# Moving the sample value expansion and the HGRN sample-state decay from the vector engine to the GPSIMD queue, and placing the output gate later in the vector engine's group

A Trainium2 kernel in raw Bass, reviewed for correctness before it was run.

## The reference

~~~python
import functools
import jax, jax.numpy as jnp
from jax import lax
import numpy as np
D_MODEL = 1024
BATCH = 1
SEQ = 512
DEPTH = 2
DEC_BATCH = 8
DEC_SEQ = 4
PAST_LEN = 4096
PAGE_SIZE = 128
MIX_WIDTH = D_MODEL
HG_HEADS = 4
HG_DK = MIX_WIDTH // 2 // HG_HEADS
HG_DV = HG_DK
RT_HEADS = 4
RT_DK = MIX_WIDTH // 2 // RT_HEADS
RT_DV = RT_DK
HG_W = HG_HEADS * HG_DK
RT_W = RT_HEADS * RT_DK
PROJ_COLS = 4 * HG_W + 4 * RT_W
SPLITS = [HG_W, 2 * HG_W, 3 * HG_W, 4 * HG_W, 4 * HG_W + RT_W, 4 * HG_W + 2 * RT_W, 4 * HG_W + 3 * RT_W]
N_META = 16
CHUNK = 64
CONV_W = 3
D_FF = 2816
ROPE_BASE = 10000.0
LN_EPS = 1e-5
F_EPS = 1e-6
ALPHA = (2 * DEPTH) ** 0.25
BETA = (8 * DEPTH) ** -0.25
kernel_name = 'hymba_hgrn2_retention_convffn_step'
def layer_norm(x, g, b):
    xf = x.astype(jnp.float32)
    mu = jnp.mean(xf, -1, keepdims=True)
    var = jnp.mean(jnp.square(xf - mu), -1, keepdims=True)
    return ((xf - mu) * lax.rsqrt(var + LN_EPS) * g + b).astype(x.dtype)
def head_rms_norm(o):
    return o * lax.rsqrt(jnp.mean(jnp.square(o), -1, keepdims=True) + LN_EPS)
def head_group_norm(o):
    mu = jnp.mean(o, -1, keepdims=True)
    var = jnp.mean(jnp.square(o - mu), -1, keepdims=True)
    return (o - mu) * lax.rsqrt(var + LN_EPS)
def rotary(x, pos):
    half = x.shape[-1] // 2
    inv = ROPE_BASE ** (-jnp.arange(half, dtype=jnp.float32) / half)
    ang = pos.astype(jnp.float32)[:, None] * inv[None, :]
    cos = jnp.cos(ang)[None, :, None, :]
    sin = jnp.sin(ang)[None, :, None, :]
    x1, x2 = x[..., :half], x[..., half:]
    return jnp.concatenate([x1 * cos - x2 * sin, x1 * sin + x2 * cos], -1)
def hgrn2_block(s0, q, k, v, log_f):
    c = q.shape[1]
    b = jnp.cumsum(log_f, axis=1)
    causal = jnp.tril(jnp.ones((c, c), bool))[None, :, :, None, None]
    diff = jnp.where(causal, b[:, :, None] - b[:, None, :], 0.0)
    decay = jnp.where(causal, jnp.exp(diff), 0.0)
    scores = jnp.einsum('bthk,btshk,bshk->bhts', q, decay, k)
    o = jnp.einsum('bhts,bshv->bthv', scores, v) + jnp.einsum('bthk,bhkv->bthv', q * jnp.exp(b), s0)
    b_last = b[:, -1]
    s_new = jnp.exp(b_last)[..., None] * s0 + jnp.einsum('bshk,bshv->bhkv', k * jnp.exp(b_last[:, None] - b), v)
    return s_new, o
def retention_block(s0, q, k, v):
    c = q.shape[1]
    log_gamma = jnp.log1p(-jnp.exp2(-5.0 - jnp.arange(RT_HEADS, dtype=jnp.float32)))
    idx = jnp.arange(c, dtype=jnp.float32)
    rel = idx[:, None] - idx[None, :]
    mask = (rel >= 0)[None]
    decay = jnp.where(mask, jnp.exp(jnp.where(mask, rel[None] * log_gamma[:, None, None], 0.0)), 0.0)
    scores = jnp.einsum('bthk,bshk->bhts', q, k) * decay[None]
    q_dec = jnp.exp((idx + 1.0)[:, None] * log_gamma[None, :])
    o = jnp.einsum('bhts,bshv->bthv', scores, v) + jnp.einsum('bthk,bhkv->bthv', q, s0) * q_dec[None, :, :, None]
    k_dec = jnp.exp((c - 1.0 - idx)[:, None] * log_gamma[None, :])
    s_new = jnp.exp(c * log_gamma)[None, :, None, None] * s0 + jnp.einsum('bshk,bshv->bhkv', k * k_dec[None, :, :, None], v)
    return s_new, o
def mix_sequence(block_fn, s0, arrays, lead):
    s, o_lead = block_fn(s0, *(a[:, :lead] for a in arrays))
    rest = tuple(a[:, lead:] for a in arrays)
    n_blocks = rest[0].shape[1] // CHUNK
    if n_blocks == 0:
        return s, o_lead
    def to_blocks(a):
        return jnp.swapaxes(a.reshape(a.shape[0], n_blocks, CHUNK, *a.shape[2:]), 0, 1)
    s, o_rest = lax.scan(lambda st, xs: block_fn(st, *xs), s, tuple(to_blocks(a) for a in rest))
    o_rest = jnp.swapaxes(o_rest, 0, 1).reshape(o_lead.shape[0], n_blocks * CHUNK, *o_lead.shape[2:])
    return s, jnp.concatenate([o_lead, o_rest], axis=1)
def token_mixer(x, pos, s_hg, s_rt, lead, lb, w_in, hg_norm_g, rt_gn_g, rt_gn_b, w_o):
    bsz, t, _ = x.shape
    f32 = jnp.float32
    proj = jnp.einsum('btd,dc->btc', x, w_in).astype(f32)
    hq, hf, hv, hg, rq, rk, rv, rg = jnp.split(proj, SPLITS, axis=-1)
    def heads(a, h):
        return a.reshape(bsz, t, h, -1)
    f_gate = lb + (1.0 - lb) * jax.nn.sigmoid(hf)
    log_f = jnp.log(jnp.maximum(f_gate, F_EPS))
    k_hg = (1.0 - lb) * jax.nn.sigmoid(-hf)
    s_hg, o_hg = mix_sequence(hgrn2_block, s_hg.astype(f32),
                              (heads(jax.nn.silu(hq), HG_HEADS), heads(k_hg, HG_HEADS),
                               heads(hv, HG_HEADS), heads(log_f, HG_HEADS)), lead)
    o_hg = head_rms_norm(o_hg).reshape(bsz, t, HG_W) * hg_norm_g * jax.nn.silu(hg)
    q_r = rotary(heads(rq, RT_HEADS), pos)
    k_r = rotary(heads(rk, RT_HEADS), pos) * (RT_DK ** -0.5)
    s_rt, o_rt = mix_sequence(retention_block, s_rt.astype(f32), (q_r, k_r, heads(rv, RT_HEADS)), lead)
    o_rt = (head_group_norm(o_rt).reshape(bsz, t, RT_W) * rt_gn_g + rt_gn_b) * jax.nn.silu(rg)
    o = jnp.concatenate([o_hg, o_rt], axis=-1).astype(x.dtype)
    return jnp.einsum('btc,cd->btd', o, w_o), s_hg, s_rt
def conv_ffn(x, conv_buf, w_a, w_b, conv_w, conv_b, w_down):
    a = jnp.einsum('btd,df->btf', x, w_a)
    g = jnp.einsum('btd,df->btf', x, w_b)
    t = a.shape[1]
    a_ext = jnp.concatenate([conv_buf.astype(a.dtype), a], axis=1)
    conv = conv_b + sum(conv_w[j] * a_ext[:, j:j + t] for j in range(CONV_W))
    h = jax.nn.gelu(conv) * g
    return jnp.einsum('btf,fd->btd', h, w_down), a_ext[:, -(CONV_W - 1):]
def trunk(x, pos, lead, s_hg, s_rt, s_conv, lb_all, w_in, hg_norm_g, rt_gn_g, rt_gn_b, w_o,
          ln1_g, ln1_b, w_a, w_b, conv_w, conv_b, w_down, ln2_g, ln2_b):
    new_hg, new_rt, new_conv = [], [], []
    for l in range(DEPTH):
        mix, h_state, r_state = token_mixer(x, pos, s_hg[l], s_rt[l], lead, lb_all[l], w_in[l],
                                            hg_norm_g[l], rt_gn_g[l], rt_gn_b[l], w_o[l])
        x = layer_norm(ALPHA * x + mix, ln1_g[l], ln1_b[l])
        ffn, c_state = conv_ffn(x, s_conv[l], w_a[l], w_b[l], conv_w[l], conv_b[l], w_down[l])
        x = layer_norm(ALPHA * x + ffn, ln2_g[l], ln2_b[l])
        new_hg.append(h_state)
        new_rt.append(r_state)
        new_conv.append(c_state)
    return x, jnp.stack(new_hg), jnp.stack(new_rt), jnp.stack(new_conv)
def setup_inputs(seed: int = 0) -> dict:
    key = jax.random.key(seed)
    ks = jax.random.split(key, 24)
    f32 = jnp.float32
    def nrm(k, shape, s):
        return jax.random.normal(k, shape, f32) * s
    col_scale = jnp.concatenate([jnp.ones((2 * HG_W,), f32), jnp.full((HG_W,), BETA, f32), jnp.ones((HG_W,), f32),
                                 jnp.ones((2 * RT_W,), f32), jnp.full((RT_W,), BETA, f32), jnp.ones((RT_W,), f32)])
    return {
        'x_prompt': nrm(ks[0], (BATCH, SEQ, D_MODEL), 1.0),
        'x_sample': nrm(ks[1], (DEC_BATCH, DEC_SEQ, D_MODEL), 1.0),
        'state_hgrn': nrm(ks[2], (DEPTH, DEC_BATCH, HG_HEADS, HG_DK, HG_DV), 0.5),
        'state_ret': nrm(ks[3], (DEPTH, DEC_BATCH, RT_HEADS, RT_DK, RT_DV), 1.0),
        'state_conv': nrm(ks[4], (DEPTH, DEC_BATCH, CONV_W - 1, D_FF), 1.0),
        'meta_tokens': nrm(ks[5], (N_META, D_MODEL), 1.0),
        'emb_ln_g': 1.0 + nrm(ks[6], (D_MODEL,), 0.02),
        'emb_ln_b': nrm(ks[7], (D_MODEL,), 0.02),
        'lb_logits': nrm(ks[8], (DEPTH, HG_W), 0.5),
        'w_in': nrm(ks[9], (DEPTH, D_MODEL, PROJ_COLS), D_MODEL ** -0.5) * col_scale,
        'hg_norm_g': 1.0 + nrm(ks[10], (DEPTH, HG_W), 0.02),
        'rt_gn_g': 1.0 + nrm(ks[11], (DEPTH, RT_W), 0.02),
        'rt_gn_b': nrm(ks[12], (DEPTH, RT_W), 0.02),
        'w_o': nrm(ks[13], (DEPTH, MIX_WIDTH, D_MODEL), MIX_WIDTH ** -0.5 * BETA),
        'ln1_g': 1.0 + nrm(ks[14], (DEPTH, D_MODEL), 0.02),
        'ln1_b': nrm(ks[15], (DEPTH, D_MODEL), 0.02),
        'w_a': nrm(ks[16], (DEPTH, D_MODEL, D_FF), D_MODEL ** -0.5),
        'w_b': nrm(ks[17], (DEPTH, D_MODEL, D_FF), D_MODEL ** -0.5),
        'conv_w': nrm(ks[18], (DEPTH, CONV_W, D_FF), CONV_W ** -0.5),
        'conv_b': nrm(ks[19], (DEPTH, D_FF), 0.02),
        'w_down': nrm(ks[20], (DEPTH, D_FF, D_MODEL), D_FF ** -0.5 * BETA),
        'ln2_g': 1.0 + nrm(ks[21], (DEPTH, D_MODEL), 0.02),
        'ln2_b': nrm(ks[22], (DEPTH, D_MODEL), 0.02),
    }
def reference(x_prompt, x_sample, state_hgrn, state_ret, state_conv, meta_tokens, emb_ln_g, emb_ln_b,
              lb_logits, w_in, hg_norm_g, rt_gn_g, rt_gn_b, w_o, ln1_g, ln1_b, w_a, w_b, conv_w, conv_b,
              w_down, ln2_g, ln2_b):
    sm = jax.nn.softmax(lb_logits.astype(jnp.float32), axis=0)
    lb_all = jnp.cumsum(sm, axis=0) - sm[0:1]
    weights = (lb_all, w_in, hg_norm_g, rt_gn_g, rt_gn_b, w_o, ln1_g, ln1_b,
               w_a, w_b, conv_w, conv_b, w_down, ln2_g, ln2_b)
    bsz, seq = x_prompt.shape[0], x_prompt.shape[1]
    meta = jnp.broadcast_to(meta_tokens.astype(x_prompt.dtype)[None], (bsz, N_META, D_MODEL))
    xp = layer_norm(jnp.concatenate([meta, x_prompt], axis=1), emb_ln_g, emb_ln_b)
    pos_p = jnp.arange(N_META + seq, dtype=jnp.int32)
    zero_hg = jnp.zeros((DEPTH, bsz, HG_HEADS, HG_DK, HG_DV), jnp.float32)
    zero_rt = jnp.zeros((DEPTH, bsz, RT_HEADS, RT_DK, RT_DV), jnp.float32)
    zero_conv = jnp.zeros((DEPTH, bsz, CONV_W - 1, D_FF), x_prompt.dtype)
    yp, hg_p, rt_p, conv_p = trunk(xp, pos_p, N_META, zero_hg, zero_rt, zero_conv, *weights)
    y_prompt = yp[:, N_META:]
    xs = layer_norm(x_sample, emb_ln_g, emb_ln_b)
    pos_s = PAST_LEN + jnp.arange(x_sample.shape[1], dtype=jnp.int32)
    y_sample, hg_s, rt_s, conv_s = trunk(xs, pos_s, x_sample.shape[1], state_hgrn, state_ret, state_conv, *weights)
    return (y_prompt, y_sample, hg_p, hg_s, rt_p, rt_s, conv_p, conv_s)
_drawn_inputs = setup_inputs
def setup_inputs(seed=0):
    import zlib
    import numpy as np
    out = dict(_drawn_inputs(seed))
    spreads = {}
    factors = {'hg_norm_g': 8.0, 'rt_gn_g': 8.0, 'rt_gn_b': 8.0, 'conv_b': 8.0}
    for name, (base, spread) in spreads.items():
        noise = np.random.default_rng([zlib.crc32(name.encode()), seed]).standard_normal(out[name].shape)
        drawn = base * np.exp(spread * noise) if base else spread * noise
        out[name] = __import__('jax').numpy.asarray(drawn.astype(out[name].dtype))
    for name, factor in factors.items():
        out[name] = (out[name] * factor).astype(out[name].dtype)
    return out
~~~

## The kernel before

This version passed the check below.

Parts that the change does not touch are left out, as marked.

~~~python
from contextlib import ExitStack
import concourse.bass as bass
import numpy as np
from concourse import mybir
F32 = mybir.dt.float32
F16 = mybir.dt.float16
ALU = mybir.AluOpType
ACT = mybir.ActivationFunctionType
P = 128
D_MODEL = 1024
DEPTH = 2
SEQ = 512
N_META = 16
DEC_BATCH = 8
DEC_SEQ = 4
PAST_LEN = 4096
HEADS = 4
D_FF = 2816
CONV_W = 3
LN_EPS = 1e-5
LOG_F_MIN = float(np.log(1e-6))
ALPHA = (2 * DEPTH) ** 0.25
TP = N_META + SEQ
TS = DEC_BATCH * DEC_SEQ
T = TP + TS
HALF = T // 2
KT = D_MODEL // P
FT = D_FF // P
KD = FT // 2
UNIT = KT * 2 * P
UNIT_D = KD * P
W_SCALE = 64.0
INV_W = 1.0 / W_SCALE
C = 96
CHUNKS = [(t, min(C, TP - t)) for t in range(0, TP, C)]
NC = len(CHUNKS)
LEVELS = (48, 24, 12, 6)
A = 6
AT = 2
SPLIT = 3 * C
REST = T - SPLIT
CLAMP = -44.0
TT5 = 5
R5 = T - 4 * P
TAIL = TP - 4 * P
RT_COLS = [TP - P * i for i in range(TT5)]
RT_OFF = [sum(RT_COLS[:i]) for i in range(TT5)]
U_P, U_O, U_F, U_D = 16, 4, 22, 16
SLOT_UNITS = (U_P + U_O + U_F + U_D) // 2
TILES = 32 + 8 + 2 * FT + 8
ACC_TILES = TILES // 2
O_TILE, F_TILE, D_TILE = 32, 40, 40 + 2 * FT
SCR_START = (11, 6, 5)
SCR_LN = (2, 1, 1)
SCR_HG = (17, 9, 8)
SCR_RT = (13, 7, 6)
SCR_CIN = (1, 1, 0)
SCR_COUT = (6, 3, 3)
SCR_LAYER = tuple(2 * a + HEADS * (b + c) + d + e for a, b, c, d, e in zip(SCR_LN, SCR_HG, SCR_RT, SCR_CIN, SCR_COUT))
OT_LAYER = 2 + HEADS + 2 * HEADS
# ... lines 61 to 71 left out
def const_tables():
# ... lines 73 to 89 left out
    pos = np.concatenate([np.arange(TP), np.tile(PAST_LEN + np.arange(DEC_SEQ), DEC_BATCH)]).astype(np.float32)
# ... lines 91 to 127 left out
def hybrid_decoder_step(nc, x_prompt, x_sample, state_hgrn, state_ret, state_conv, meta_tokens, emb_ln_g, emb_ln_b,
# ... lines 129 to 147 left out
    SEQS = DEC_BATCH * HEADS
    with ExitStack() as ctx:
        def sb(name, shape, dt=F32):
            return ctx.enter_context(nc.sbuf_tensor(name, shape, dt))
        def sem(name):
            return ctx.enter_context(nc.semaphore(name))
        tab = sb("tab", [P, n_const])
        X = sb("X", [P, KT, T])
        XH, XL = sb("XH", [P, KT, T], F16), sb("XL", [P, KT, T], F16)
        OHL = sb("OHL", [P, 2 * KT, T], F16)
        OH, OL = OHL[:, 0:KT, :], OHL[:, KT:2 * KT, :]
        stage = sb("stage", [P, 2, UNIT])
        WH, WL = sb("WH", [P, 2, UNIT], F16), sb("WL", [P, 2, UNIT], F16)
        shared = sb("shared", [P, FT * T])
        HHL = shared[:, :].bitcast(F16).rearrange("p (k t) -> p k t", k=2 * FT)
        HH, HL = HHL[:, 0:FT, :], HHL[:, FT:2 * FT, :]
        Z = sb("Z", [P, len(LEVELS), TP])
        DK, DQ = sb("DK", [P, TP]), sb("DQ", [P, TP])
# ... lines 166 to 171 left out
        KTOK, VTOK, SC = part(NC * P), part(NC * P), part(NC * P)
        KVTOK = shared[:, 0:2 * NC * P].rearrange("p (n c) -> p n c", n=2)
        S0, SN = part(DEC_BATCH * P), part(DEC_BATCH * P)
        PTR = part(RT_OFF[-1] + TAIL)
        SQ, R, TO = part(T), part(T), part(T)
        assert at[0] <= FT * T - D_FF
        CIN = shared[0:2 * DEC_BATCH, FT * T - D_FF:FT * T]
        CSO = OHL[:, :, :].rearrange("p k t -> p (k t)").bitcast(F32)[0:2 + 2 * DEC_BATCH, 0:D_FF]
        XT = shared[:, 0:TT5 * D_MODEL].rearrange("p (i d) -> p i d", i=TT5)
        S0b, SNb = (t.rearrange("p (b v) -> p b v", b=DEC_BATCH) for t in (S0, SN))
        S1, S2, SQT, MU, MSQ, VAR, RSTD, MR = B, Q, E, T1, T2, T3, QS, QD
        AX, CX = (T1, T2), (T3, Fb)
        VX = sb("VX", [TS, DEC_BATCH, P])
        KVTS = sb("KVTS", [TS, 2, P])
        PTS = sb("PTS", [C, TP])
        PTSS = sb("PTSS", [TS, TS])
        RSB = sb("RSB", [P, P])
        KVS = sb("KVS", [P, TS])
        EN = sb("EN", [P, TS])
        AS = sb("AS", [P, DEC_BATCH, CONV_W - 1 + DEC_SEQ])
        CST = sb("CST", [P, FT, 2 * DEC_BATCH])
        CSB = sb("CSB", [P, FT, 2 + 2 * DEC_BATCH])
# ... lines 194 to 198 left out
        LBT, OMLB = sb("LBT", [P, DEPTH * HEADS]), sb("OMLB", [P, DEPTH * HEADS])
        LE = sb("LE", [P, 6, HEADS])
# ... lines 201 to 207 left out
        ACC = ctx.enter_context(nc.psum_tensor("ACC", [P, 2, 2, 512], F32))
        OT = ctx.enter_context(nc.psum_tensor("OT", [P, 2, 512], F32))
        SCR = ctx.enter_context(nc.psum_tensor("SCR", [P, 2, 512], F32))
# ... lines 211 to 222 left out
        y_ready, sq_ready, sq_used, sums_ready = sem("y_ready"), sem("sq_ready"), sem("sq_used"), sem("sums_ready")
        mu_ready, var_ready, rstd_ready, mr_ready = sem("mu_ready"), sem("var_ready"), sem("rstd_ready"), sem("mr_ready")
        ln_mul, ln_sub, ln_out, x_ready = sem("ln_mul"), sem("ln_sub"), sem("ln_out"), sem("x_ready")
        f_ready, lnf_parts, f2_ready, k_ready = sem("f_ready"), sem("lnf_parts"), sem("f2_ready"), sem("k_ready")
        q_clamped, q_sig, diff_ready, exps_ready = sem("q_clamped"), sem("q_sig"), sem("diff_ready"), sem("exps_ready")
        ew_ready, v_ready, g_raw, g_clamped, g_sig, g_ready = (
            sem(n) for n in ("ew_ready", "v_ready", "g_raw", "g_clamped", "g_sig", "g_ready"))
        tok_ready, vx_ready, pts_ready, states_ready = sem("tok_ready"), sem("vx_ready"), sem("pts_ready"), sem("states_ready")
        decays_used = sem("decays_used")
        e_ready = sem("e_ready")
        sn_ready, s0_in, sn_stored, fin_stored, fin_ready = (
            sem("sn_ready"), sem("s0_in"), sem("sn_stored"), sem("fin_stored"), sem("fin_ready"))
        o_copied, oc_ready, hsq_ready, hr_ready = sem("o_copied"), sem("oc_ready"), sem("hsq_ready"), sem("hr_ready")
        to_ready, oh_ready, ol_ready = sem("to_ready"), sem("oh_ready"), sem("ol_ready")
        cin_in, cst_ready, a_ready, conv_ready, gelu_ready = (
            sem("cin_in"), sem("cst_ready"), sem("a_ready"), sem("conv_ready"), sem("gelu_ready"))
        ht_ready, hh_ready, h_ready, cso_ready, cso_stored = (
            sem("ht_ready"), sem("hh_ready"), sem("h_ready"), sem("cso_ready"), sem("cso_stored"))
        out_ready, out_stored = sem("out_ready"), sem("out_stored")
# ... lines 242 to 253 left out
        def scr_cout(l):
            s = scr_ln1(l)
            return Scratch((s.full, *s.bank), SCR_LN)
        def bcast(ap, n):
            return ap.unsqueeze(2).to_broadcast([ap.shape[0], ap.shape[1], n])
        def level_halves(n, src=None):
# ... lines 260 to 264 left out
        def _(sp):
# ... lines 266 to 272 left out
            def load(s, j, halves_):
                sp.wait_ge(w_lo[s], 1 + j)
                for dst, src in halves_:
                    sp.dma_start(dst, src).then_inc(stage_full[s], 16)
# ... lines 277 to 307 left out
        def _(pool):
            for n, counter in enumerate((fin_stored, sn_stored, cso_stored)):
                pool.dma_start(unread[0:1, n:n + 1], consts[0:1, 0:1]).then_inc(counter, 16)
            nc.gpsimd.memset(PTS[:, :], 0.0).then_inc(pts_zero, 1)
            def move(ready, out, src, done):
                pool.wait_ge(params_ready, 1)
                pool.wait_ge(*ready)
                pool.dma_start(out, src).then_inc(done, 16)
            def norm_middle(n):
                pool.wait_ge(mr_ready, n + 1)
                for m in range(KT):
                    pool.wait_ge(ln_mul, n * KT + m + 1)
                    nc.gpsimd.tensor_tensor(X[:, m, :], X[:, m, :], MR[:, 0:T], ALU.subtract).then_inc(ln_sub, 1)
            def head_states(l, p, kind, s0_v, sn_v, fin_v, fin_src):
                hh = l * 2 * HEADS + kind * HEADS + p
                ot_done = l * OT_LAYER + 1 + (p if kind == 0 else HEADS + 2 * p)
                move((ot_full, ot_done), S0b, s0_v[ds(l * SEQS + p, DEC_BATCH, HEADS)].rearrange("b k v -> k b v"), s0_in)
                move((fin_ready, hh + 1), fin_v[ds((l * HEADS + p) * P, P), :], fin_src, fin_stored)
                move((sn_ready, hh + 1), sn_v[ds(l * SEQS + p, DEC_BATCH, HEADS)].rearrange("b k v -> k b v"), SNb, sn_stored)
            with pool.Fori(0, DEPTH) as l:
                norm_middle(2 * l)
                move((acc_full, 1 + l * TILES), CIN, cin_v[ds(l * 2 * DEC_BATCH, 2 * DEC_BATCH), :], cin_in)
                with pool.Fori(0, HEADS) as p:
                    head_states(l, p, 0, s0_hg_v, sn_hg_v, fin_hg_v, SC[:, (NC - 1) * P:NC * P])
                with pool.Fori(0, HEADS) as p:
                    head_states(l, p, 1, s0_rt_v, sn_rt_v, fin_rt_v, RSB[:, :])
                norm_middle(2 * l + 1)
                move((cso_ready, l + 1), cp_v[ds(l * 2, 2), :], CSO[0:2, :], cso_stored)
                move((cso_ready, l + 1), cs_v[ds(l * 2 * DEC_BATCH, 2 * DEC_BATCH), :], CSO[2:18, :], cso_stored)
            norm_middle(2 * DEPTH)
            pool.wait_ge(fin_stored, 16 + 16 * DEPTH * 2 * HEADS)
            pool.wait_ge(sn_stored, 16 + 16 * DEPTH * 2 * HEADS)
            pool.wait_ge(cso_stored, 16 + 32 * DEPTH)
        @block.tensor
        def _(pe):
# ... lines 343 to 361 left out
            def norm_stats(n, ot, scr):
                pe.wait_ge(sums_ready, n + 1)
                pe.wait_ge(ot_read, 1 + ot)
                for h in range(2):
                    last = mm(OT[:, h, 0:HALF], ones_ln, S1[:, h * HALF:(h + 1) * HALF], start=True, stop=True)
# ... lines 367 to 371 left out
            def products(acc, s, width, col, wk, xh, xl, xk, n, first, final, wait_k=None, between=()):
                for k in range(n):
                    for step in between[k] if between else ():
                        step()
                    if wait_k is not None:
                        pe.wait_ge(wait_k[0], wait_k[1] + k)
                    for w, x in ((WH, xh), (WH, xl), (WL, xh)):
# ... lines 379 to 384 left out
            def gemm_tile(l, j, s, c, half_tile, xh, xl, wait_k=None, between=()):
                if c == 0:
                    pe.wait_ge(w_lo[s], 1 + j + 1)
                pe.wait_ge(acc_read[c], 1 + l * ACC_TILES + half_tile)
                products(c, s, 2 * P, c * P, lambda k: k, xh, xl, 0, KT, True, True, wait_k, between).then_inc(acc_full, 1)
            def job(scr, bank):
                _, free = scr.job(bank)
                pe.wait_ge(scr_read[bank], free)
            def hg_steps(l, p, scr, slots):
# ... lines 394 to 432 left out
                def state_steps(n):
                    if n == 0:
                        pe.wait_ge(tok_ready, hh + 1)
                    job(scr, 1 - n)
                    for c in range(4 * n, min(4 * n + 4, NC)):
# ... lines 438 to 441 left out
                def output(c):
                    if c == 0:
                        pe.wait_ge(pts_ready, hh + 1)
                        pe.wait_ge(states_ready, l * HEADS + p + 1)
                        pe.wait_ge(s0_in, 16 * (hh + 1))
                        pe.wait_ge(ot_read, 1 + l * OT_LAYER + 1 + p)
                    t, w = CHUNKS[c]
                    o = OT[:, c // 3, (c % 3) * C:(c % 3) * C + w]
# ... lines 450 to 467 left out
            def sample_steps(hh, scr, n, bank):
                if n == 0:
                    pe.wait_ge(vx_ready, hh + 1)
                job(scr, bank)
                mm(SCR[:, bank, :], KVTS[:, 0, :], VX[:, 4 * n:4 * n + 4, :].rearrange("p b v -> p (b v)"),
# ... lines 473 to 481 left out
            def rt_steps(l, p, scr):
# ... lines 483 to 513 left out
                def output(h):
                    if h == 0:
                        pe.wait_ge(pts_ready, hh + 1)
                        pe.wait_ge(s0_in, 16 * (hh + 1))
                        pe.wait_ge(ot_read, 1 + l * OT_LAYER + 1 + HEADS + 2 * p)
                    a, b = ((0, SPLIT), (SPLIT, TP))[h]
                    tiles = [i for i in range(TT5) if i * P < b]
# ... lines 521 to 533 left out
                def variance():
                    pe.wait_ge(hsq_ready, hh + 1)
                    pe.wait_ge(ot_read, 1 + l * OT_LAYER + 2 + HEADS + 2 * p)
                    mm(OT[:, 0, 0:SPLIT], ones_h, SQ[:, 0:SPLIT], start=True, stop=True)
                    mm(OT[:, 1, 0:REST], ones_h, SQ[:, SPLIT:T], start=True, stop=True).then_inc(ot_full, 1)
# ... lines 539 to 546 left out
                return steps
            def group(l, g, steps=()):
                j = l * SLOT_UNITS + g
                for n in range(4):
# ... lines 551 to 553 left out
            def conv_states(l):
# ... lines 555 to 558 left out
                last.then_inc(scr_full, 1)
            def output_projection(l, steps):
                j = l * SLOT_UNITS + 8
                pe.wait_ge(w_lo[0], 1 + j + 1)
                for c in range(2):
                    pe.wait_ge(acc_read[c], 1 + l * ACC_TILES + O_TILE // 2)
                    products(c, 0, 2 * P, c * P, lambda k: k, OH, OL, 0, KT - 1, True, False,
                             (ol_ready, l * 2 * HEADS + 1) if c == 0 else None,
# ... lines 567 to 571 left out
                for c in range(2):
                    products(c, 0, 2 * P, c * P, lambda k: KT - 1, OH, OL, KT - 1, 1, False, True,
                             (ol_ready, (l + 1) * 2 * HEADS)).then_inc(acc_full, 1)
                for n in range(2, 8):
                    gemm_tile(l, j + n // 4, n // 2 % 2, n % 2, O_TILE // 2 + n // 2, OH, OL)
            transpose_params()
            transpose_x(Scratch((1, 1, 0)))
            with pe.Fori(0, DEPTH) as l:
# ... lines 580 to 601 left out
                with pe.Fori(0, KT // 2) as q:
                    for c in range(2):
                        j = l * SLOT_UNITS + 21 + 2 * q + c
                        pe.wait_ge(acc_read[c], 1 + l * ACC_TILES + D_TILE // 2 + q)
                        for s in range(2):
                            pe.wait_ge(w_lo[s], 1 + j + 1)
                            products(c, s, P, 0, lambda k: k, HH, HL, s * KD, KD, s == 0, s == 1,
                                     (h_ready, 1 + l * FT + s * KD + 1) if c == 0 else None
                                     ).then_inc(acc_full if s == 1 else half_used, 1)
            norm_stats(2 * DEPTH, DEPTH * OT_LAYER, Scratch(base(DEPTH)))
            scr = Scratch(base(DEPTH), SCR_LN)
# ... lines 613 to 622 left out
        def _(act):
# ... lines 624 to 642 left out
            def squares(n, m, y):
                act.wait_ge(y_ready, y)
                act.wait_ge(sq_used, 1 + n * KT + m)
                src = X[:, m, :] if isinstance(m, int) else X[:, ds(m, 1), :].rearrange("p o t -> p (o t)")
                f(SQT[:, 0:T], src, ACT.Square).then_inc(sq_ready, 1)
            def norm_apply(n, ot, last=False):
                act.wait_ge(ot_full, ot + 1)
                src = OT[:, :, 0:HALF]
                f(halves(MU[:, 0:T]), src, ACT.Copy)
                f(halves(MSQ[:, 0:T]), src, ACT.Square).then_inc(ot_read, 1)
                act.drain().then_inc(mu_ready, 1)
                act.wait_ge(var_ready, n + 1)
# ... lines 655 to 669 left out
            def read_acc(buf, c, tile, done):
                act.wait_ge(acc_full, 1 + tile + 1)
                f(halves(buf[:, 0:T]), ACC[:, c, :, 0:HALF], ACT.Copy, scale=INV_W).then_inc(acc_read[c], 1)
                if done is not None:
                    act.drain().then_inc(done, 1)
# ... lines 675 to 688 left out
                f(EN[:, :], B[:, TP:T], ACT.Exp, scale=-1.0)
                for n in range(len(LEVELS)):
                    for z, sign in zip(level_halves(n), (-1.0, 1.0)):
                        f(z, z, ACT.Exp, scale=sign)
                f(DQ[:, :], DK[:, :], ACT.Exp)
                f(DK[:, :], DK[:, :], ACT.Exp, scale=-1.0).then_inc(exps_ready, 1)
            def hg_query(l, p):
                act.wait_ge(q_clamped, l * HEADS + p + 1)
                sigmoid(T1, T, q_sig)
                act.wait_ge(decays_used, 1 + l * 2 * HEADS + p)
                f(E[:, 0:T], B[:, 0:T], ACT.Exp).then_inc(e_ready, 1)
            def out_gate(hh):
                act.wait_ge(g_clamped, hh + 1)
                sigmoid(R, T, g_sig)
            def hg_a(l, p, scr):
                for bank, dst in ((1, KTOK), (0, VTOK)):
                    full, _ = scr.job(bank)
                    act.wait_ge(scr_full, full)
                    f(dst[0:C, 0:4 * P], SCR[0:C, bank, :], ACT.Copy).then_inc(scr_read[bank], 1)
# ... lines 708 to 715 left out
                act.wait_ge(scr_full, full)
                f(KVTS[:, :, :], SCR[0:TS, 0, 0:2 * P].rearrange("p (n v) -> p n v", n=2), ACT.Copy).then_inc(scr_read[0], 1)
                act.drain().then_inc(tok_ready, 1)
            def hg_c(l, p):
                act.wait_ge(ot_full, l * OT_LAYER + 2 + p)
# ... lines 721 to 725 left out
            eps_h = tab[:, eps_at + 5:eps_at + 6]
            def hg_d(l, p, scr):
                hh = l * 2 * HEADS + p
                act.wait_ge(g_ready, hh + 1)
# ... lines 730 to 745 left out
            def rt_a(l, p, scr):
# ... lines 747 to 759 left out
                f(KVTS[:, 0, :], SCR[0:TS, 0, 2 * P:3 * P], ACT.Copy, scale=tab[0:TS, ds(cols["k_dec_s"][0] + p, 1)])
                f(KVTS[:, 1, :], SCR[0:TS, 0, 3 * P:4 * P], ACT.Copy).then_inc(scr_read[0], 1)
                act.drain().then_inc(tok_ready, 1)
                for bank in (1, 0, 1, 0, 1):
                    scr.job(bank)
            def rt_b(l, p, scr):
# ... lines 766 to 772 left out
                f(SQ[:, 0:SPLIT], OT[:, 0, 0:SPLIT], ACT.Copy)
                f(SQ[:, SPLIT:T], OT[:, 1, 0:REST], ACT.Copy).then_inc(ot_read, 1)
                act.drain().then_inc(o_copied, 1)
            def rt_c(l, p):
                act.wait_ge(oc_ready, l * HEADS + p + 1)
                f(SQ[:, :], TO[:, :], ACT.Square).then_inc(hsq_ready, 1)
            def rt_d(l, p):
# ... lines 780 to 782 left out
                f(R[:, 0:SPLIT], OT[:, 0, 0:SPLIT], ACT.Ln, bias=eps_h)
                f(R[:, SPLIT:T], OT[:, 1, 0:REST], ACT.Ln, bias=eps_h).then_inc(ot_read, 1)
                act.drain()
                f(R[:, :], R[:, :], ACT.Exp, scale=-0.5).then_inc(hr_ready, 1)
                high_output(HEADS + p, hh)
            def rt_stages(l, p):
                s = scr_rt(l, p)
                return (lambda: rt_a(l, p, s)), (lambda: rt_b(l, p, s)), None, (lambda: rt_c(l, p)), (lambda: rt_d(l, p))
            def group(l, g, head, kind, stages=(None,) * 5):
                a, b, squares_, c, d = stages
                j, tile = l * SLOT_UNITS + g, l * TILES + 4 * g
# ... lines 794 to 828 left out
            with act.Fori(0, DEPTH) as l:
# ... lines 830 to 854 left out
                nc.scalar.preload_act_table(ACT.Gelu_apprx_tanh)
                act.wait_ge(sn_stored, 16 + (l + 1) * 2 * HEADS * 16)
                act.wait_ge(fin_stored, 16 + (l + 1) * 2 * HEADS * 16)
                with act.Fori(0, FT // 2) as i:
                    n0 = l * FT + 2 * i
                    split_hi(1, l * SLOT_UNITS + 10 + i, (acc_full, 1 + l * TILES + F_TILE + 4 * i))
                    for c in range(2):
                        act.wait_ge(h_ready, 1 + n0)
                        act.wait_ge(acc_full, 1 + l * TILES + F_TILE + 4 * i + c + 1)
                        f(halves(AX[c][:, 2:2 + T]), ACC[:, c, :, 0:HALF], ACT.Copy, scale=INV_W)
                        f(halves(CX[c][:, 0:T]), ACC[:, c, :, 0:HALF], ACT.Identity, scale=CW2[:, ds(n0 + c, 1)],
                          bias=par[:, ds(l * P + CONV_W * FT + 2 * i + c, 1)]).then_inc(acc_read[c], 1)
                        act.drain().then_inc(a_ready, 1)
                    split_hi(0, l * SLOT_UNITS + 11 + i, (acc_full, 1 + l * TILES + F_TILE + 4 * i + 2))
# ... lines 869 to 913 left out
        def _(dve):
            tt, ts, stt = nc.vector.tensor_tensor, nc.vector.tensor_scalar, nc.vector.scalar_tensor_tensor
            def split_lo(s, j, width=UNIT):
                dve.wait_ge(w_hi[s], j + 1)
                stt(out=WL[:, s, 0:width], in0=stage[:, s, 0:width], scalar=W_SCALE, in1=WH[:, s, 0:width],
                    op0=ALU.mult, op1=ALU.subtract).then_inc(w_lo[s], 1)
            def row(m):
                return X[:, m, :] if isinstance(m, int) else X[:, ds(m, 1), :].rearrange("p o t -> p (o t)")
# ... lines 922 to 925 left out
            def add_sums(n, m):
                tt(S1[:, 0:T], S1[:, 0:T], row(m), ALU.add)
                dve.wait_ge(sq_ready, n * KT + m + 1)
                tt(S2[:, 0:T], S2[:, 0:T], SQT[:, 0:T], ALU.add).then_inc(sq_used, 1)
                dve.drain()
            def residual(l, n, m, c, tile):
                dve.wait_ge(acc_full, 1 + l * TILES + tile + 1)
                stt(out=halves(row(m)), in0=ACC[:, c, :, 0:HALF], scalar=INV_W / ALPHA, in1=halves(row(m)),
                    op0=ALU.mult, op1=ALU.add).then_inc(acc_read[c], 1)
                dve.drain().then_inc(y_ready, 1)
                add_sums(n, m)
# ... lines 937 to 954 left out
            def hg_gate(l, p, tile):
                n = l * HEADS + p
                dve.wait_ge(acc_full, 1 + tile + 1)
                ts(halves(Fb[:, 0:T]), ACC[:, 0, :, 0:HALF], INV_W, CLAMP, ALU.mult, ALU.max).then_inc(acc_read[0], 1)
                dve.drain().then_inc(f_ready, 1)
                dve.wait_ge(lnf_parts, n + 1)
# ... lines 961 to 967 left out
            def hg_exponents(l, p):
# ... lines 969 to 977 left out
                tt(DK[:, :].rearrange("p (b t) -> p b t", t=A), B[:, 0:TP].rearrange("p (b t) -> p b t", t=A),
                   bcast(B[:, AT:TP:A], A), ALU.subtract).then_inc(diff_ready, 1)
            def hg_query(l, p, j, mixed, steps):
                n = l * HEADS + p
                dve.wait_ge(acc_read[1], 1 + l * ACC_TILES + 2 * p + 1)
                ts(T1[:, 0:T], Q[:, 0:T], CLAMP, None, ALU.max).then_inc(q_clamped, 1)
                dve.wait_ge(k_ready, n + 1)
# ... lines 985 to 1000 left out
                split_lo(0, j)
                dve.wait_ge(e_ready, n + 1)
                if mixed is not None:
                    dve.wait_ge(ot_full, mixed)
                tt(QD[:, 0:T], Q[:, 0:T], E[:, 0:T], ALU.mult)
                dve.drain().then_inc(ew_ready, 1)
            def rotate(c, dst):
                tt(halves(T1[0:64, 0:T]), ACC[64:P, c, :, 0:HALF], halves(sinT[64:P, :]), ALU.mult)
                tt(halves(T1[64:P, 0:T]), ACC[0:64, c, :, 0:HALF], halves(sinT[0:64, :]), ALU.mult)
                tt(halves(T2[:, 0:T]), ACC[:, c, :, 0:HALF], halves(cosT), ALU.mult).then_inc(acc_read[c], 1)
                dve.drain()
                tt(dst[:, 0:T], T1[:, 0:T], T2[:, 0:T], ALU.add)
            def rt_key(tile):
                dve.wait_ge(acc_full, 1 + tile + 1)
                rotate(0, KE)
            def rt_query(l, p, j, tile, mixed):
                dve.wait_ge(acc_full, 1 + tile + 1)
                split_lo(0, j)
                if mixed is not None:
# ... lines 1020 to 1022 left out
                tt(QS[:, TP:T], QD[:, TP:T], tab[:, ds(cols["q_dec"][0] + p * TS, TS)], ALU.mult)
                dve.drain().then_inc(ew_ready, 1)
            def clamp_gate(hh):
                dve.wait_ge(g_raw, hh + 1)
                ts(R[:, :], G[:, 0:T], CLAMP, None, ALU.max).then_inc(g_clamped, 1)
            def out_gate(hh):
                dve.wait_ge(g_sig, hh + 1)
                tt(G[:, 0:T], G[:, 0:T], R[:, :], ALU.mult).then_inc(g_ready, 1)
                dve.drain()
            def expand_values(hh):
                dve.wait_ge(tok_ready, hh + 1)
                tt(VX[:, :, :], KVTS[:, 1:2, :].to_broadcast([TS, DEC_BATCH, P]), bcast(seqm[0:TS, :], P),
                   ALU.mult).then_inc(vx_ready, 1)
            def decay_states(hh, decayed):
                dve.wait_ge(s0_in, 16 * (hh + 1))
                dve.wait_ge(sn_stored, 16 + 16 * hh)
                decayed()
                dve.drain().then_inc(decays_used, 1)
            def add_sample_steps(scr, banks):
                for n, bank in enumerate(banks):
                    full, _ = scr.job(bank)
                    dve.wait_ge(scr_full, full)
                    w = SN[:, 512 * n:512 * (n + 1)]
                    tt(w, w, SCR[:, bank, :], ALU.add).then_inc(scr_read[bank], 1)
                dve.drain().then_inc(sn_ready, 1)
            def hg_scores(l, p, scr):
                hh = l * 2 * HEADS + p
                def keep_level(n, chunks, bank, o):
# ... lines 1051 to 1069 left out
                    dve.drain()
                    last = keep_level(*first, bank, 0)
                    if n and second is not None:
                        dve.drain()
                        last = keep_level(*second, bank, REST_HG)
                    last.then_inc(scr_read[bank], 1)
                dve.drain().then_inc(pts_ready, 1)
            def hg_states(l, p, scr):
                hh = l * 2 * HEADS + p
                expand_values(hh)
                dve.wait_ge(fin_stored, 16 + 16 * hh)
                for n in range(2):
                    full, _ = scr.job(1 - n)
                    if n:
                        dve.drain()
                    dve.wait_ge(scr_full, full)
                    for c in range(4 * n, min(4 * n + 4, NC)):
                        u, s = SCR[:, 1 - n, (c - 4 * n) * P:(c - 4 * n + 1) * P], SC[:, c * P:(c + 1) * P]
                        if c == 0:
                            last = nc.vector.tensor_copy(s, u)
                        else:
                            if c > 4 * n:
                                dve.drain()
                            end = sum(CHUNKS[c])
                            last = stt(out=s, in0=SC[:, (c - 1) * P:c * P], scalar=E[:, end - 1:end], in1=u,
                                       op0=ALU.mult, op1=ALU.add)
                    last.then_inc(scr_read[1 - n], 1)
                dve.drain().then_inc(states_ready, 1)
                dve.drain().then_inc(fin_ready, 1)
                last_e = E[:, TP + DEC_SEQ - 1:T:DEC_SEQ]
                decay_states(hh, lambda: tt(SNb, S0b, bcast(last_e, P), ALU.mult))
            def low_output(row_, hh):
                dve.wait_ge(oh_ready, hh + 1)
                tt(OL[:, ds(row_, 1), :].rearrange("p o t -> p (o t)"), TO[:, :], OH[:, ds(row_, 1), :].rearrange("p o t -> p (o t)"),
                   ALU.subtract).then_inc(ol_ready, 1)
            def hg_d(l, p):
                hh = l * 2 * HEADS + p
                dve.wait_ge(hr_ready, hh + 1)
                tt(TO[:, 0:SPLIT], OT[:, 0, 0:SPLIT], R[:, 0:SPLIT], ALU.mult)
                tt(TO[:, SPLIT:T], OT[:, 1, 0:REST], R[:, SPLIT:T], ALU.mult).then_inc(ot_read, 1)
                dve.drain()
                stt(out=TO[:, :], in0=TO[:, :], scalar=par[:, ds(l * HEADS + 2 * P + ROW_HG + p, 1)], in1=G[:, 0:T],
                    op0=ALU.mult, op1=ALU.mult).then_inc(to_ready, 1)
                low_output(p, hh)
            def hg_stages(l, p):
                s = scr_hg(l, p)
                def states():
                    for b in (1, 0, 1, 0):
                        s.job(b)
                    hg_states(l, p, s)
                return (lambda: hg_scores(l, p, s)), states, None, (lambda: hg_d(l, p)), (lambda: add_sample_steps(s, (1, 0)))
            def rt_a(l, p, scr):
                hh = l * 2 * HEADS + HEADS + p
                bank = 1
                for job in RT_JOBS:
                    full, _ = scr.job(bank)
                    dve.wait_ge(scr_full, full)
                    for i, t0, t1, o in job:
                        r = P if i < 4 else TAIL
                        u, w = t0 - i * P, t1 - t0
                        last = tt(PTR[0:r, RT_OFF[i] + u:RT_OFF[i] + u + w], SCR[0:r, bank, o:o + w],
                                  tab[0:r, ds(decay_at + p * TP + u, w)], ALU.mult)
                    if job is RT_JOBS[-1]:
                        last = tt(PTSS[:, :], SCR[0:TS, bank, TAIL:TAIL + TS], tab[0:TS, ds(cols["mask_rt"][0] + p * TS, TS)], ALU.mult)
                    last.then_inc(scr_read[bank], 1)
                    bank = 1 - bank
                dve.drain().then_inc(pts_ready, 1)
                expand_values(hh)
            def rt_b(l, p, scr):
                hh = l * 2 * HEADS + HEADS + p
                scr.job(0)
                decay_states(hh, lambda: ts(SN[:, :], S0[:, :], tab[:, ds(cols["gamma4"][0] + p, 1)], None, ALU.mult))
                add_sample_steps(scr, (1, 0))
            def rt_c(l, p, scr):
                for bank, (a, b) in ((1, (0, SPLIT)), (0, (SPLIT, T))):
                    full, _ = scr.job(bank)
                    dve.wait_ge(scr_full, full)
# ... lines 1147 to 1161 left out
                    s.job(b)
                return (lambda: rt_a(l, p, s)), (lambda: rt_b(l, p, s)), (lambda: rt_c(l, p, s)), (lambda: rt_d(l, p))
            def group(l, g, head, kind, stages=(None,) * 4, mixed=None, mixed_kind=None):
                a, b, c, d, *steps = stages
                j, tile = l * SLOT_UNITS + g, l * TILES + 4 * g
                hh = l * 2 * HEADS + kind * HEADS + head
                if a is not None:
                    a()
                split_lo(1, j)
                if d is not None and c is None:
                    out_gate(hh - 1)
                if kind == 0:
                    hg_gate(l, head, tile)
                    hg_exponents(l, head)
                    if b is not None:
                        b()
                    hg_query(l, head, j + 1, mixed, steps)
                else:
                    if mixed_kind == 0:
                        dve.wait_ge(tok_ready, hh)
                    rt_key(tile)
                    if b is not None:
                        b()
                    for step in steps:
                        step()
                    rt_query(l, head, j + 1, tile + 1, mixed)
                if c is not None:
                    out_gate(hh - 1)
                    c()
                if d is not None:
                    d()
                clamp_gate(hh)
            for counter in (*w_lo, acc_full, *acc_read, ot_read, sq_used, h_ready, decays_used):
                dve.drain().then_inc(counter, 1)
            dve.wait_ge(params_ready, 1)
            lb = par[:, 2 * P + ROW_LB:2 * P + ROW_LB + 2 * HEADS].rearrange("p (l h) -> p l h", l=DEPTH)
            for l in range(DEPTH):
                ts(CW2[:, l * FT:(l + 1) * FT], par[:, l * P + 2 * FT:l * P + 3 * FT], INV_W, None, ALU.mult)
            tt(LE[:, 0, :], lb[:, 0, :], lb[:, 1, :], ALU.max)
            dve.drain()
            for l in range(DEPTH):
                last = tt(LE[:, 1 + l, :], lb[:, l, :], LE[:, 0, :], ALU.subtract)
# ... lines 1204 to 1232 left out
            with dve.Fori(0, DEPTH) as l:
# ... lines 1234 to 1252 left out
                dve.wait_ge(cst_ready, l + 1)
                dve.wait_ge(sn_stored, 16 + (l + 1) * 2 * HEADS * 16)
                dve.wait_ge(fin_stored, 16 + (l + 1) * 2 * HEADS * 16)
                for c in range(2):
                    nc.vector.memset(AX[c][:, 0:2], 0.0)
                dve.drain()
                with dve.Fori(0, FT // 2) as i:
# ... lines 1260 to 1278 left out
                    for c in range(2):
                        cx = CX[c]
                        dve.wait_ge(gelu_ready, n0 + c + 1)
                        dve.wait_ge(acc_full, 1 + l * TILES + F_TILE + 4 * i + 3 + c)
                        stt(out=halves(cx[:, 0:T]), in0=ACC[:, c, :, 0:HALF], scalar=INV_W, in1=halves(cx[:, 0:T]),
                            op0=ALU.mult, op1=ALU.mult).then_inc(acc_read[c], 1)
                        dve.drain().then_inc(ht_ready, 1)
                    for c in range(2):
                        one = lambda t: t[:, ds(2 * i + c, 1), :].rearrange("p o t -> p (o t)")
                        dve.wait_ge(hh_ready, n0 + c + 1)
                        tt(one(HL), CX[c][:, 0:T], one(HH), ALU.subtract).then_inc(h_ready, 1)
                zero_sums()
                def down(q, last):
# ... lines 1292 to 1300 left out
N_PARAM_DMAS = 2 * DEPTH + 2 * (2 * DEPTH + 1) + 4
RT_JOBS = [[(0, 0, SPLIT, 0)], [(0, SPLIT, TP, 0)], [(1, P, TP, 0)],
           [(2, 2 * P, TP, 0), (3, 3 * P, TP, TP - 2 * P)], [(4, 4 * P, TP, 0)]]
HG_SLOTS = ([1, 2, 3, 4, 5, 6, 7], [8, 9, 10, 11], [13, 14], [26, 27], [23, 24, 24, 25, 25, 26], [28, 29])
HG_SLOTS_RT = ([1, 2, 3, 4, 5, 6, 7], [8, 9, 10, 11], [12, 13], [14, 15], [19, 20, 21, 22, 23, 23], [27, 28])
REST_HG = TP - SPLIT
LEFT, RIGHT = CHUNKS[:3], CHUNKS[3:]
HG_JOBS = [(0, (1, RIGHT), (0, None)), (1, (1, LEFT), None), (0, (2, LEFT), None), (1, (2, RIGHT), (3, RIGHT)),
           (0, (3, LEFT), None), (1, (4, LEFT), None), (0, (4, RIGHT), None)]
RT_SLOTS = ([3, 4, 5], [6, 7, 8, 9, 10], [11], [12, 13], [15, 16], [21, 22], [28])
_INS = ['x_prompt', 'x_sample', 'state_hgrn', 'state_ret', 'state_conv', 'meta_tokens', 'emb_ln_g', 'emb_ln_b',
        'lb_logits', 'w_in', 'hg_norm_g', 'rt_gn_g', 'rt_gn_b', 'w_o', 'ln1_g', 'ln1_b', 'w_a', 'w_b', 'conv_w',
        'conv_b', 'w_down', 'ln2_g', 'ln2_b']
_OUTS = [(1, SEQ, D_MODEL), (DEC_BATCH, DEC_SEQ, D_MODEL), (DEPTH, 1, HEADS, P, P), (DEPTH, DEC_BATCH, HEADS, P, P),
         (DEPTH, 1, HEADS, P, P), (DEPTH, DEC_BATCH, HEADS, P, P), (DEPTH, 1, CONV_W - 1, D_FF),
         (DEPTH, DEC_BATCH, CONV_W - 1, D_FF)]
def kernel(**inputs):
# ... lines 1318 to 1321 left out
    for name in _INS:
        a = np.ascontiguousarray(inputs[name])
        arrays[f"in_{name}_dram"] = a
        args.append(nc.dram_tensor(f"in_{name}_dram", a.shape, mybir.dt.from_np(a.dtype), kind="ExternalInput").ap())
    tables = const_tables()
    arrays["in_tables_dram"] = tables
    args.append(nc.dram_tensor("in_tables_dram", tables.shape, F32, kind="ExternalInput").ap())
    for i, shape in enumerate(_OUTS):
        args.append(nc.dram_tensor(f"out_{i}_dram", shape, F32, kind="ExternalOutput").ap())
# ... lines 1331 to 1334 left out
~~~

## The change

The vector engine is the busy engine in the token mixer, so two SBUF-only multiplications leave it. These are the masked expansion of the sample values into `VX` for every head, and the decay of the sample states `S0` into `SN` for the HGRN heads. Both now sit in the Pool routine `head_states`, between the DMAs that already bring `S0` in and store `SN`. A new counter, `sn_decayed`, tells the vector engine when it may add the sample updates and tells the scalar engine when `E` may be overwritten. The vector engine's `out_gate` also moves behind the state work, so that `states_ready` and the sample sums come earlier.

~~~diff
--- before.py
+++ after.py
@@ -228,9 +228,9 @@
         ew_ready, v_ready, g_raw, g_clamped, g_sig, g_ready = (
             sem(n) for n in ("ew_ready", "v_ready", "g_raw", "g_clamped", "g_sig", "g_ready"))
         tok_ready, vx_ready, pts_ready, states_ready = sem("tok_ready"), sem("vx_ready"), sem("pts_ready"), sem("states_ready")
         decays_used = sem("decays_used")
-        e_ready = sem("e_ready")
+        sn_decayed, e_ready = sem("sn_decayed"), sem("e_ready")
         sn_ready, s0_in, sn_stored, fin_stored, fin_ready = (
             sem("sn_ready"), sem("s0_in"), sem("sn_stored"), sem("fin_stored"), sem("fin_ready"))
         o_copied, oc_ready, hsq_ready, hr_ready = sem("o_copied"), sem("oc_ready"), sem("hsq_ready"), sem("hr_ready")
         to_ready, oh_ready, ol_ready = sem("to_ready"), sem("oh_ready"), sem("ol_ready")
@@ -321,8 +321,15 @@
             def head_states(l, p, kind, s0_v, sn_v, fin_v, fin_src):
                 hh = l * 2 * HEADS + kind * HEADS + p
                 ot_done = l * OT_LAYER + 1 + (p if kind == 0 else HEADS + 2 * p)
                 move((ot_full, ot_done), S0b, s0_v[ds(l * SEQS + p, DEC_BATCH, HEADS)].rearrange("b k v -> k b v"), s0_in)
+                pool.wait_ge(tok_ready, hh + 1)
+                nc.gpsimd.tensor_tensor(VX[:, :, :], KVTS[:, 1:2, :].to_broadcast([TS, DEC_BATCH, P]), bcast(seqm[0:TS, :], P),
+                                        ALU.mult).then_inc(vx_ready, 1)
+                if kind == 0:
+                    pool.wait_ge(s0_in, 16 * (hh + 1))
+                    pool.wait_ge(sn_stored, 16 + 16 * hh)
+                    nc.gpsimd.tensor_tensor(SNb, S0b, bcast(E[:, TP + DEC_SEQ - 1:T:DEC_SEQ], P), ALU.mult).then_inc(sn_decayed, 1)
                 move((fin_ready, hh + 1), fin_v[ds((l * HEADS + p) * P, P), :], fin_src, fin_stored)
                 move((sn_ready, hh + 1), sn_v[ds(l * SEQS + p, DEC_BATCH, HEADS)].rearrange("b k v -> k b v"), SNb, sn_stored)
             with pool.Fori(0, DEPTH) as l:
                 norm_middle(2 * l)
@@ -694,9 +701,10 @@
                 f(DK[:, :], DK[:, :], ACT.Exp, scale=-1.0).then_inc(exps_ready, 1)
             def hg_query(l, p):
                 act.wait_ge(q_clamped, l * HEADS + p + 1)
                 sigmoid(T1, T, q_sig)
-                act.wait_ge(decays_used, 1 + l * 2 * HEADS + p)
+                act.wait_ge(decays_used, 1 + l * HEADS + p)
+                act.wait_ge(sn_decayed, 1 + l * HEADS + p)
                 f(E[:, 0:T], B[:, 0:T], ACT.Exp).then_inc(e_ready, 1)
             def out_gate(hh):
                 act.wait_ge(g_clamped, hh + 1)
                 sigmoid(R, T, g_sig)
@@ -1028,17 +1036,13 @@
             def out_gate(hh):
                 dve.wait_ge(g_sig, hh + 1)
                 tt(G[:, 0:T], G[:, 0:T], R[:, :], ALU.mult).then_inc(g_ready, 1)
                 dve.drain()
-            def expand_values(hh):
-                dve.wait_ge(tok_ready, hh + 1)
-                tt(VX[:, :, :], KVTS[:, 1:2, :].to_broadcast([TS, DEC_BATCH, P]), bcast(seqm[0:TS, :], P),
-                   ALU.mult).then_inc(vx_ready, 1)
             def decay_states(hh, decayed):
                 dve.wait_ge(s0_in, 16 * (hh + 1))
                 dve.wait_ge(sn_stored, 16 + 16 * hh)
                 decayed()
-                dve.drain().then_inc(decays_used, 1)
+                dve.drain()
             def add_sample_steps(scr, banks):
                 for n, bank in enumerate(banks):
                     full, _ = scr.job(bank)
                     dve.wait_ge(scr_full, full)
@@ -1075,9 +1079,8 @@
                     last.then_inc(scr_read[bank], 1)
                 dve.drain().then_inc(pts_ready, 1)
             def hg_states(l, p, scr):
                 hh = l * 2 * HEADS + p
-                expand_values(hh)
                 dve.wait_ge(fin_stored, 16 + 16 * hh)
                 for n in range(2):
                     full, _ = scr.job(1 - n)
                     if n:
@@ -1094,11 +1097,13 @@
                             last = stt(out=s, in0=SC[:, (c - 1) * P:c * P], scalar=E[:, end - 1:end], in1=u,
                                        op0=ALU.mult, op1=ALU.add)
                     last.then_inc(scr_read[1 - n], 1)
                 dve.drain().then_inc(states_ready, 1)
+                dve.drain().then_inc(decays_used, 1)
                 dve.drain().then_inc(fin_ready, 1)
-                last_e = E[:, TP + DEC_SEQ - 1:T:DEC_SEQ]
-                decay_states(hh, lambda: tt(SNb, S0b, bcast(last_e, P), ALU.mult))
+            def sample_states(l, p, scr):
+                dve.wait_ge(sn_decayed, 1 + l * HEADS + p + 1)
+                add_sample_steps(scr, (1, 0))
             def low_output(row_, hh):
                 dve.wait_ge(oh_ready, hh + 1)
                 tt(OL[:, ds(row_, 1), :].rearrange("p o t -> p (o t)"), TO[:, :], OH[:, ds(row_, 1), :].rearrange("p o t -> p (o t)"),
                    ALU.subtract).then_inc(ol_ready, 1)
@@ -1116,9 +1121,9 @@
                 def states():
                     for b in (1, 0, 1, 0):
                         s.job(b)
                     hg_states(l, p, s)
-                return (lambda: hg_scores(l, p, s)), states, None, (lambda: hg_d(l, p)), (lambda: add_sample_steps(s, (1, 0)))
+                return (lambda: hg_scores(l, p, s)), states, None, (lambda: hg_d(l, p)), (lambda: sample_states(l, p, s))
             def rt_a(l, p, scr):
                 hh = l * 2 * HEADS + HEADS + p
                 bank = 1
                 for job in RT_JOBS:
@@ -1133,9 +1138,8 @@
                         last = tt(PTSS[:, :], SCR[0:TS, bank, TAIL:TAIL + TS], tab[0:TS, ds(cols["mask_rt"][0] + p * TS, TS)], ALU.mult)
                     last.then_inc(scr_read[bank], 1)
                     bank = 1 - bank
                 dve.drain().then_inc(pts_ready, 1)
-                expand_values(hh)
             def rt_b(l, p, scr):
                 hh = l * 2 * HEADS + HEADS + p
                 scr.job(0)
                 decay_states(hh, lambda: ts(SN[:, :], S0[:, :], tab[:, ds(cols["gamma4"][0] + p, 1)], None, ALU.mult))
@@ -1167,15 +1171,15 @@
                 hh = l * 2 * HEADS + kind * HEADS + head
                 if a is not None:
                     a()
                 split_lo(1, j)
-                if d is not None and c is None:
-                    out_gate(hh - 1)
                 if kind == 0:
                     hg_gate(l, head, tile)
                     hg_exponents(l, head)
                     if b is not None:
                         b()
+                    if d is not None:
+                        out_gate(hh - 1)
                     hg_query(l, head, j + 1, mixed, steps)
                 else:
                     if mixed_kind == 0:
                         dve.wait_ge(tok_ready, hh)
@@ -1183,16 +1187,18 @@
                     if b is not None:
                         b()
                     for step in steps:
                         step()
+                    if steps:
+                        out_gate(hh - 1)
                     rt_query(l, head, j + 1, tile + 1, mixed)
                 if c is not None:
                     out_gate(hh - 1)
                     c()
                 if d is not None:
                     d()
                 clamp_gate(hh)
-            for counter in (*w_lo, acc_full, *acc_read, ot_read, sq_used, h_ready, decays_used):
+            for counter in (*w_lo, acc_full, *acc_read, ot_read, sq_used, h_ready, decays_used, sn_decayed):
                 dve.drain().then_inc(counter, 1)
             dve.wait_ge(params_ready, 1)
             lb = par[:, 2 * P + ROW_LB:2 * P + ROW_LB + 2 * HEADS].rearrange("p (l h) -> p l h", l=DEPTH)
             for l in range(DEPTH):
~~~

## The check

The check is the build for the chip, then a run in the instruction-level simulator with its race detector on. The run must end, and the outputs must be finite and agree with the reference within bounds. The ways it can end:

A. it passes
B. a data race: two accesses to the same memory (SBUF, PSUM or DRAM) that nothing orders, a PSUM bank conflict among them
C. a semaphore race: a wait that different increments can meet, or an increment or clear that is not ordered with a wait and can change what the wait sees
D. deadlock or hang: instructions wait on each other for ever, whether the build finds the cycle, the simulator stops, or the run times out
E. NaN or inf turns up in an output or on the way
F. wrong values: finite, but they differ from the reference by more than the check allows
G. a read of memory that was never written or still holds another tile's data, or an access out of bounds
H. the build refuses the kernel: no space, an operand or instruction that the hardware rules do not allow, or a check of the builder such as low-precision accumulation
I. the chip stops the program with an error

## The review, before the run

**`E`, the greatest risk.**
- Pool now reads `E[:, TP + DEC_SEQ - 1:T:DEC_SEQ]`. ACT writes head p's `E` in `hg_query` of group p and signals `act.drain().then_inc(tok_ready, 1)` from `hg_a` one group later, so Pool's `tok_ready` wait covers the read.
- The overwrite by head p+1 waits for both readers. DVE signals `decays_used` after the scan in `hg_states`, and Pool signals `sn_decayed`.
- `E` is also `SQT`. ACT's `squares` waits `y_ready`, which DVE gives only after `sample_states` of head 3 has waited for `sn_decayed`.

**Counts.**
- `decays_used` starts at 1 and now rises 4 per layer, because `decay_states` no longer increments it. The wait `1 + l * HEADS + p` needs 1..4 in layer 0 and 5..8 in layer 1, which matches.
- `sn_decayed` starts at 1 through the DVE init loop and rises 4 per layer. DVE waits for 2..5, then 6..9.
- Pool's first increment follows `tok_ready` 1, hence DVE's initial increment, so the two sources are ordered.
- `vx_ready` rises 8 per layer, in `hh` order.

**`SN` and `S0`.**
- Pool writes `SNb` after `s0_in` and `sn_stored` at `16 + 16 * hh`. DVE adds to it after `sn_decayed`, and the store waits for `sn_ready`.
- The next `S0` load follows `sn_ready` in Pool's own order, so Pool's read has finished. PE's read is covered by the `ot_full` wait.
- Retention heads keep the DVE path, with a drain before the sums.

**`VX` and `KVTS`.**
- PE waits for `vx_ready`.
- Pool rewrites `VX` only after the previous head's `sn_ready`, which follows DVE's `scr_full` waits on both sample products.
- ACT rewrites `KVTS` after the next head's transposes. Those follow PE's sample products and so Pool's read.

**The `tok_ready` wait lost from DVE.** This is the doubtful place: in `rt_a` it stood before `rt_key`, which overwrites `KE`.
- ACT's `rt_a` reads its token jobs first and then skips `(1, 0, 1, 0, 1)`, the five score jobs. So PE issues the transposes before the scores.
- The totals agree: 3 + 5 + 1 + 2 + 2 = 13 jobs, with 7 and 6 per bank, as in `SCR_RT`.
- DVE's `scr_full` waits on the scores therefore prove that the transposes have read `KE`.
- In the mixed group the scores come first, and the explicit `dve.wait_ge(tok_ready, hh)` remains.
- In `hg_states` the state products themselves wait for `tok_ready` on PE, so `scr_full` carries that order.

**`out_gate`.**
- It still runs once per head: `d is not None` for HGRN groups, `if steps` for the mixed group, `c is not None` for retention.
- For the HGRN heads, ACT needs `g_ready` only in `hg_d`, after `hg_c` has waited for the outputs. Those outputs already need `states_ready`.
- In the mixed group the sample products sit at slots 14 and 15, ahead of outputs at 19 to 23, so waiting for them first closes no cycle.
- DVE has already passed `g_raw`, `hr_ready` and `oh_ready` in the previous group, so a later `g_sig` wait drops no visible ordering.

**Deadlock on Pool.** For head hh it needs the previous head's `fin_ready` and `sn_ready`, the previous output, and this head's `tok_ready`. All come from earlier groups or from the start of this one. ACT's `sn_decayed` wait follows its own `hg_a`.

**Operands.** All are SBUF tensors. The Trainium skill (PSUM page) bars GPSIMD from PSUM, and none is touched. The shapes [32, 8, 128] and [128, 8, 128] and the fp32 products are the same as on DVE. Pool reads only its own partitions, so its cores do not exchange data.

**Least trust.** It goes to hidden lines: whether `seqm` is visible in the Pool block, whether another wait still uses the old `decays_used` count, and whether hidden DVE work uses `E` between `hg_states` and `e_ready`. The visible code suggests none of these.

A 0.86, B 0.05, C 0.01, D 0.03, E 0.005, F 0.015, G 0.01, H 0.015, I 0.005

Forecast: A.

## The result

The version passed the check.

## Which parts matter

Each of these was run through the same check:

- the change without its part at lines 698 to 1035 (from `act.wait_ge(decays_used, 1 + l * 2 * HEADS + p)`) of the kernel before: failed with a data race ("RaceCondition: Single-core race (core 0) / WRITE(E) without proper synchronization with prior op READ(E) which is Pool instruction #21, but this WRITE is only synchronized with Pool instructions through #17. / Prior Instruction I-409 :  PL TensorTensor wait:S[sn_stored]>=R[Pool_tmp_406] out=[dt.float32@shared_set+3328:[[12320, 128], [1, 1024]]] in=[dt.float32@shared_set+2304:[[12320, 128], [1, 1024]], dt.float32@E_set+531:[[562, 128], [4, 8], [0, 128]]] op=AluOpType.mult  update:S[sn_decayed]++1")

## Why

The change gives `E` a second reader on another engine. DVE still scans with `scalar=E[:, end - 1:end]`, and Pool now reads `E[:, TP + DEC_SEQ - 1:T:DEC_SEQ]` for the sample decay. ACT overwrites `E` for the next head in `hg_query`, so that write must wait for both readers.

**`E`.** ACT waits for `decays_used`, which DVE raises after its scan, and then for Pool:

`act.wait_ge(sn_decayed, 1 + l * HEADS + p)`

The run with lines 698 to 1035 left out decides this place. It put back `act.wait_ge(decays_used, 1 + l * 2 * HEADS + p)`, and the `sn_decayed` wait was gone. In layer 0 the old and new `decays_used` thresholds are both `1 + p`, so there only the missing `sn_decayed` wait differs.

The checker reported a WRITE of `E` not ordered after a Pool read of `E`. The printed Pool instruction reads `E_set+531` in 8 steps of 4. With `TP` = 528 that is `TP + DEC_SEQ - 1` = 531, and the instruction updates `sn_decayed`. The text printed above does not name the writer. The write that lost its wait is `f(E[:, 0:T], B[:, 0:T], ACT.Exp)`.

**Threshold of `decays_used`.** It starts at 1 and now rises once per HGRN head, 4 per layer, because `decay_states` ends in a plain `dve.drain()`. ACT waits for 1..4, then 5..8.
- The old formula would ask for 9 at the first head of layer 1, where only 5 have been signalled. ACT would then wait in `hg_query` for counts that come from this head's own later scan and from the heads after it. The failing run reported the race instead, so this hang is not run.
- Had the retention heads kept incrementing, the new thresholds would be met too early in layer 1 and would no longer by themselves cover DVE's scan (not run). The `q_clamped` wait, which DVE signals after `hg_states` in its own order, would still stand in front of the write.

**Start value of `sn_decayed`.** The DVE init loop gives it 1, so ACT passes at the first head. Without that start, ACT would stop in `hg_query`, ahead of its own `hg_a`. Pool's increment needs `tok_ready` from that later `hg_a`, so neither would move (not run).

**`SN` and `S0`.** Pool waits for `s0_in` and `sn_stored` before writing `SNb`. DVE waits with `dve.wait_ge(sn_decayed, 1 + l * HEADS + p + 1)` before adding, and the store waits for `sn_ready`. Without the `+ 1` at the end, DVE could add before Pool had written (not run).

**`VX` and `KVTS`.** Pool writes `VX` after `tok_ready` and PE reads it after `vx_ready`. In Pool's order the next write comes after `move((sn_ready, hh + 1), ...)`. DVE raises `sn_ready` only after its `scr_full` waits on both sample products, so PE has finished with the old `VX`.

**The lost `tok_ready` wait on DVE.** `expand_values` held it. For HGRN heads PE waits for `tok_ready` before the state products, so DVE's `scr_full` waits still carry that order. The mixed group keeps `dve.wait_ge(tok_ready, hh)`. For retention heads the order appears to come from the score jobs that follow the transposes. The PE lines are left out above, and the passing race check supports the reading.

**`out_gate`.** Its three conditions run it once in each group that carries a previous head's stages: `d is not None` for HGRN groups, `if steps` in the mixed group, `c is not None` for retention.

**Not settled.** One part was left out in a run. The need for the `VX` move, the `out_gate` move and the other waits is argued from the code only, and no run shows whether the kernel became faster.

## On a chip

The pass does not show that the change gains time on a chip. The Trainium skill, in its GPSIMD page, puts two-input elementwise work on that engine at about half VectorE's speed, with SBUF interfaces shared with VectorE, so the moved multiplications may hold up DVE instructions. No chip run is shown.

## The review in hindsight

The review was right, and it put the decisive place first: "The overwrite by head p+1 waits for both readers." The run with the ACT part left out confirms that the Pool wait is necessary, because the checker then reports exactly a write of `E` against Pool's read.

The count "rises 4 per layer, because `decay_states` no longer increments it" was the other deciding step, since it shows that the new formula fits the increments in both layers. The review left most of its doubt on lines it could not see, and the pass bears out its reading of the visible ones.

It could have added that the old `decays_used` wait gives the same threshold in layer 0. That would have shown that the new `decays_used` formula adds no ordering there, and that Pool's read is left to the `sn_decayed` wait.

## What to carry to other kernels

When an operation moves to another engine, list every buffer it reads as well as those it writes, and check that the next writer of each, and the readers of what it writes, are ordered after the new engine too. A counter signalled by the engine that used to do the work does not cover the new reader unless that engine has itself waited for it first: without the wait on the new counter, the run here failed with a race on an input. When a signal moves or is dropped for some trips, recount its threshold over every loop trip.
